# A change to a kernel

A Trainium2 kernel in raw Bass. Each change is traced through the code before it is run; then its result is given, and at the end why.

## The inputs

From the reference program:

~~~python
D_MODEL = 1024
BATCH = 1
SEQ = 1024
DEPTH = 1
DEC_BATCH = 8
DEC_SEQ = 8
PAST_LEN = 512
PAGE_SIZE = 128
DIFF_HEADS = 8
DIFF_HEAD_DIM = 64
DIFF_V_DIM = 2 * DIFF_HEAD_DIM
ROT_DIM = DIFF_HEAD_DIM // 4
ROPE_THETA = 500000.0
Q_BLOCK = 128
RET_HEADS = 4
RET_KEY_DIM = 256
RET_VALUE_DIM = 512
RET_THETA = 10000.0
RET_CHUNK = 128
FFN_HIDDEN = ((8 * D_MODEL // 3 + 255) // 256) * 256
NORM_EPS = 1e-5
NEG_INF = -1e30
DIFF_QK_W = DIFF_HEADS * 2 * DIFF_HEAD_DIM
DIFF_V_W = DIFF_HEADS * DIFF_V_DIM
RET_QK_W = RET_HEADS * RET_KEY_DIM
RET_V_W = RET_HEADS * RET_VALUE_DIM
IN_WIDTHS = (DIFF_QK_W, DIFF_QK_W, DIFF_V_W, RET_QK_W, RET_QK_W, RET_V_W, RET_V_W, D_MODEL, D_MODEL)
IN_W = sum(IN_WIDTHS)
kernel_name = "hybrid_diffattn_retention_decode_step"
F32 = jnp.float32
_drawn_inputs = setup_inputs
def setup_inputs(seed: int = 0) -> dict:
    key = jax.random.key(seed)
    ks = jax.random.split(key, 24)
    n_pages = PAST_LEN // PAGE_SIZE
    n_used = DEC_BATCH * n_pages
    n_phys = n_used + n_used // 4
    page_table = jax.random.permutation(ks[0], n_phys)[:n_used].reshape(DEC_BATCH, n_pages).astype(jnp.int32)
    def nrm(k, shape, scale):
        return scale * jax.random.normal(k, shape, F32)
    return {
        "x_prompt": nrm(ks[1], (BATCH, SEQ, D_MODEL), 1.0),
        "x_sample": nrm(ks[2], (DEC_BATCH, DEC_SEQ, D_MODEL), 1.0),
        "cache_k": nrm(ks[3], (DEPTH, n_phys, PAGE_SIZE, DIFF_HEADS, 2, DIFF_HEAD_DIM), 1.0),
        "cache_v": nrm(ks[4], (DEPTH, n_phys, PAGE_SIZE, DIFF_HEADS, DIFF_V_DIM), 1.0),
        "state_ret": nrm(ks[5], (DEPTH, DEC_BATCH, RET_HEADS, RET_KEY_DIM, RET_VALUE_DIM), 0.5),
        "page_table": page_table,
        "norm_mix_g": 1.0 + nrm(ks[6], (DEPTH, D_MODEL), 0.02),
        "w_in": nrm(ks[7], (DEPTH, D_MODEL, IN_W), D_MODEL ** -0.5),
        "b_gate": nrm(ks[8], (DEPTH, 2 * D_MODEL), 0.02),
        "lambda_q1": nrm(ks[9], (DEPTH, DIFF_HEAD_DIM), 0.1),
        "lambda_k1": nrm(ks[10], (DEPTH, DIFF_HEAD_DIM), 0.1),
        "lambda_q2": nrm(ks[11], (DEPTH, DIFF_HEAD_DIM), 0.1),
        "lambda_k2": nrm(ks[12], (DEPTH, DIFF_HEAD_DIM), 0.1),
        "subln_g": 1.0 + nrm(ks[13], (DEPTH, DIFF_V_DIM), 0.02),
        "w_pa": nrm(ks[14], (DEPTH, DIFF_V_W, D_MODEL), DIFF_V_W ** -0.5),
        "w_pb": nrm(ks[15], (DEPTH, RET_V_W, D_MODEL), RET_V_W ** -0.5),
        "w_o": nrm(ks[16], (DEPTH, D_MODEL, D_MODEL), D_MODEL ** -0.5),
        "norm_ffn_g": 1.0 + nrm(ks[17], (DEPTH, D_MODEL), 0.02),
        "w_gu": nrm(ks[18], (DEPTH, D_MODEL, 2 * FFN_HIDDEN), D_MODEL ** -0.5),
        "w_down": nrm(ks[19], (DEPTH, FFN_HIDDEN, D_MODEL), FFN_HIDDEN ** -0.5),
        "norm_final_g": 1.0 + nrm(ks[20], (D_MODEL,), 0.02),
    }
def setup_inputs(seed=0):
    import zlib
    import numpy as np
    out = dict(_drawn_inputs(seed))
    spreads = {}
    factors = {'b_gate': 8.0,
     'lambda_q1': 8.0,
     'lambda_k1': 8.0,
     'subln_g': 6.538,
     'norm_ffn_g': 4.284,
     'norm_final_g': 2.957}
    for name, (base, spread) in spreads.items():
        noise = np.random.default_rng([zlib.crc32(name.encode()), seed]).standard_normal(out[name].shape)
        drawn = base * np.exp(spread * noise) if base else spread * noise
        out[name] = __import__('jax').numpy.asarray(drawn.astype(out[name].dtype))
    for name, factor in factors.items():
        out[name] = (out[name] * factor).astype(out[name].dtype)
    return out
~~~

## The kernel

This version passes the check below. Parts that the changes do not touch are left out, as marked.

~~~python
import math
from contextlib import ExitStack
import numpy as np
import concourse.bass as bass
from concourse import mybir
F = mybir.dt.float32
R = mybir.dt.float32r
I32 = mybir.dt.int32
BF = mybir.dt.bfloat16
ALU = mybir.AluOpType
ACT = mybir.ActivationFunctionType
AX = mybir.AxisListType
D = 1024
TP = 1024
DB, DS = 8, 8
TS = DB * DS
T = TP + TS
NT = TP // 128 + 1
SAMPLE = NT - 1
KD = D // 128
PAST, PAGE = 512, 128
NPG = PAST // PAGE
N_PHYS = 40
DH, DHD, DV = 8, 64, 128
RH, RK, RV = 4, 256, 512
CH = 128
NC = TP // CH
FFN = 2816
NEG = -1e30
EPS = 1e-5
LAM_INIT = 0.8 - 0.6 * math.exp(-0.3 * 0)
WN = 512
N_TM = 14
N_FM = 8
N_GU = FFN // 256
DOWN_K = [8, 8, 6]
CHUNKS = [(0, 384), (384, 384), (768, 320)]
RING = 6
QA, KA, VA, QR, KR, VR = 0, 1024, 2048, 3072, 4096, 5120
PW = N_TM * WN
G_R, G_A, G_B = 0, 2048, 3072
W_TM, W_FM = 0, N_TM
W_PA = W_FM + N_FM
W_PB = W_PA + 2
W_O = W_PB + 4
W_GU = W_O + 2
W_DN = W_GU + N_GU
N_W = W_DN + 2 * len(DOWN_K)
W_NK = [KD] * W_DN + [k for k in DOWN_K for _ in range(2)]
# ... lines 50 to 56 stand in the diff
V_LAST = ("g0", "h0", "g1", "h1", "g", "h")
S_LAST = ("sig0", "sig1", "sig")
def v_names(n):
    return V_LAST if n == PAIRS - 1 else V_STEPS[plain(n)]
def s_names(n):
    return S_LAST if n == PAIRS - 1 else S_STEPS[plain(n)]
def pair_bank(n, block, c):
    if n == PAIRS - 1:
        return 4 + 2 * c + block if c < 2 else block
    return RING + c if n == 0 and block == 0 and c < 2 else 3 * block + c
def plain(n):
    return n < FRONT or n == PAIRS - 1
def operand(n, name=None):
    return sum(len(OPERANDS[plain(m)]) for m in range(n)) + (OPERANDS[plain(n)].index(name) if name else 0)
def v_step(n, name):
    return len(BY_DVE) + sum(len(v_names(m)) for m in range(n)) + v_names(n).index(name) + 1
def s_step(n, name):
    return sum(len(s_names(m)) for m in range(n)) + s_names(n).index(name) + 1
N_OPERANDS = operand(PAIRS)
DN_PART = [(0, 2), (2, 3), (3, NT)]
LAST_ORDER = [*range(NT - 2), SAMPLE, NT - 2]
def dn_place(w, t):
    return banks_before(w) + (LAST_ORDER.index(t) if w == N_W - 1 else t)
BY_DVE = [5, 6, 7]
PIECES = 2 * KD - len(BY_DVE) - 4
def split_count(w, h):
    if w == 0:
        return 4 * (h + 1) - (len(BY_DVE) if h else 0)
    return KD - len(BY_DVE) + 4 * (h + 1) if w == 1 else PIECES + 2 * w + h + 1
def tile_no(w):
    return w - N_GU if w >= W_DN else w
def rows(t):
    return TS if t == SAMPLE else 128
def banks_before(w):
    n = 0
    for v in range(w):
        if v == W_GU:
            n += 2 * NT
        n += 0 if W_GU <= v < W_DN else NT if v < W_FM or W_O <= v < W_GU or v >= W_DN else 12
    return n + (2 * NT if w == W_GU else 0)
class Count:
    def __init__(self, sem):
        self.sem, self.n, self.i, self.per = sem, 0, None, 0
    def loop(self, i, per):
        self.i, self.per, self.at = i, per, self.n
    def end(self, rounds):
        assert self.n - self.at == self.per, (self.n - self.at, self.per)
        self.n = self.at + self.per * rounds
        self.i = None
    def value(self):
        return self.n if self.i is None else self.i * self.per + self.n
    def done(self, ins):
        ins.then_inc(self.sem, 1)
        self.n += 1
    def wait(self, eng):
        eng.wait_ge(self.sem, self.value())
def hybrid_layer(nc, x_prompt, x_sample, cache_k, cache_v, state_ret, page_table, norm_mix_g, w_in, b_gate,
                 lambda_q1, lambda_k1, lambda_q2, lambda_k2, subln_g, w_pa, w_pb, w_o, norm_ffn_g, w_gu,
                 w_down, norm_final_g, c_ident, c_rope_diff, c_rope_ret, c_causal, c_comb,
                 c_ret, c_ret_new, c_ret_qdec,
                 y_prompt, y_sample, k_prompt, v_prompt, ret_prompt, k_sample, v_sample, ret_sample):
    ctx = ExitStack()
    sb = lambda name, shape, dt=F, st=ctx: st.enter_context(nc.sbuf_tensor(name, shape, dt))
    sem = lambda name: ctx.enter_context(nc.semaphore(name))
    proj = nc.dram_tensor("proj", [T, PW], F).ap()
    gates = nc.dram_tensor("gates", [4 * D, T], F).ap()
    a_t = nc.dram_tensor("a_t", [D, T], F).ap()
    r_t = nc.dram_tensor("r_t", [2 * D, T], F).ap()
    h_t = nc.dram_tensor("h_t", [FFN, T], F).ap()
    ident = sb("ident", [128, 128])
    gain = sb("gain", [128, T])
    rope_diff = sb("rope_diff", [128, NT, 2, 16])
    stage = [sb(f"stage{h}", [128, KD // 2, WN]) for h in range(2)]
    w_h = [sb(f"w_h{s}", [128, KD, WN], R) for s in range(2)]
    w_l = [sb(f"w_l{s}", [128, KD, WN], R) for s in range(2)]
    edge = sb("edge", [128, 3328])
# ... lines 133 to 164 left out
    psum = ctx.enter_context(nc.psum_tensor("psum", [128, 8, 512], F))
# ... lines 166 to 168 left out
    op_split = sem("op_split")
# ... lines 170 to 189 left out
    block = ctx.enter_context(nc.Block())
# ... lines 191 to 236 left out
    def gpsimd_program(pool):
        def split(w, s, nk=KD, used=None, beat=None, done=None, no=None, loaded=None):
            if used is not None:
                pool.wait_ge(bank_full, used)
            if done is not None:
                pool.wait_ge(op_done, done)
            no, loaded = (w, w * 32) if no is None else (no, loaded)
            for h in range(2):
# ... lines 245 to 247 left out
                for a, b in pairs:
                    src = stage[h][:, a - lo:b - lo, :]
                    if beat is not None:
# ... lines 251 to 255 left out
                for a, b in pairs:
                    if beat is not None:
# ... lines 258 to 290 left out
        for n in range(PAIRS):
            for name in OPERANDS[plain(n)]:
# ... lines 293 to 295 left out
        for w in range(W_DN, N_W):
            first = {W_DN: operand(PAIRS - 1), W_DN + 1: N_OPERANDS}
            split(w, w % 2, W_NK[w], used=None if w in first else banks_before(w - 1), done=first.get(w),
                  no=tile_no(w), loaded=32 * W_GU + 64 * N_GU + 32 * (w - W_DN))
    def norm_no(tag, t):
        return LAST_ORDER.index(t) if tag == "final" else t
# ... lines 302 to 329 left out
    def dve_scale_tile(dve, tag, src, t, place=None):
        p, s = rows(t), norm_sems[tag]
        if place is not None and t >= 2:
            dve.wait_ge(bank_full, place(1) + 1)
        nc.vector.scalar_tensor_tensor(scaled_rows(tag, t), src[0:p, t, :], rstd[0:p, t:t + 1], gain[0:p, 0:D], ALU.mult,
                                       ALU.mult).then_inc(s["scaled"], 1)
    def pe_norm_tile(pe, tag, t, place):
        p, (full, free, bank) = rows(t), norm_banks[tag]
        pe.wait_ge(norm_sems[tag]["scaled"], t + 1)
        for b in range(2):
            g = place(b)
# ... lines 341 to 347 left out
    def act_high_tile(act, tag, t, place, xh, xs, bs=range(2)):
        for b in bs:
            g = place(b)
# ... lines 351 to 355 left out
    def dve_low_tile(dve, tag, t, place, xh, xl, xs):
        for b in range(2):
            g = place(b)
# ... lines 359 to 365 left out
    def pe_token_tile(pe, xh, xl, xs, s, split, g, nk=KD, ready=None, ahead=None, behind=None, steps=None, pieces=False,
                      inside=None):
        for t, ks in steps or [(t, range(nk)) for t in range(NT)]:
            count, bank = g(t)
            if ks[0] == 0:
                if ahead is not None:
                    ahead(t)
                pe.wait_ge(bank_free, count + 1)
            for k in ks:
                if inside is not None and (t, k) in inside:
                    pe_norm_tile(pe, "mix", inside[t, k], lambda b: 2 * inside[t, k] + b)
                if t == 0 and pieces and split == 1 and k in BY_DVE:
                    pe.wait_ge(v_done, BY_DVE.index(k) + 1)
                elif t == 0 and (pieces or k % 4 == 0):
                    pe.wait_ge(w_split, split + (k if pieces else k // 4))
                state = ready(t, k) if ready is not None else None
                if state is not None:
# ... lines 383 to 391 left out
            if ks[-1] == nk - 1:
                last.then_inc(bank_full, 1)
                if behind is not None:
                    behind(t)
    def pe_feature_tile(pe, xh, xl, s, split, g, order=range(4), free=None, ready=None, beside=None):
        for j, m in enumerate(order):
# ... lines 398 to 401 left out
            for k in range(KD):
                if beside is not None:
# ... lines 404 to 406 left out
                if j == 0 and ready is not None:
# ... lines 408 to 415 left out
                if free is not None and j == 3 and k < KD - 1:
# ... lines 417 to 424 left out
    def sp_project(sp):
# ... lines 426 to 445 left out
        def store(i, j, t, n_roped, n_raw):
            u = NT * j + t
            if n_roped is not None:
                sp.wait_ge(roped, n_roped)
            if n_raw is not None:
# ... lines 451 to 660 left out
    def x_index(x):
        return X_ORDER.index(x)
# ... lines 663 to 762 left out
    def pe_turn(pe, x):
# ... lines 764 to 769 left out
        else:
            m = X_LOADS.index(x)
# ... lines 772 to 1048 left out
    class Beside:
# ... lines 1050 to 1052 left out
        def to(self, kg):
            while self.at is not None and self.at < kg:
# ... lines 1055 to 1447 left out
    def gate_bank(q):
        return {3 * ROWS - 2: BA, 3 * ROWS - 1: BG}.get(q, BG + q % 2)
# ... lines 1450 to 1785 left out
    def act_gates(act):
# ... lines 1787 to 1830 left out
        def gate_steps():
            for row in range(ROWS):
                for x in range(24):
# ... lines 1834 to 1837 left out
                    if row == ROWS - 1 and x in HIGH_AT:
                        act_refill(act, 0, HIGH_AT.index(x))
# ... lines 1840 to 1884 left out
    def dve_gates(dve):
# ... lines 1886 to 1944 left out
        def gate_steps():
            for row in range(ROWS):
                for x in range(24):
# ... lines 1948 to 1951 left out
                    if row == ROWS - 1 and x in LOW_AT:
                        dve_refill(dve, 0, LOW_AT.index(x))
# ... lines 1954 to 1994 left out
            at = chunk_kg(c)
            beside.to(at + 4)
            if c:
                gated(c - 1)
            new_state(c, 0)
            beside.to(at + 7)
            normalise(c)
            beside.to(at + 9)
            new_state(c, 1)
            beside.to(at + 16)
            if c + 1 < CHB:
                between(c + 1)
        beside.to(math.inf)
        gated(CHB - 1)
        dve_refill(dve, 0, KD - 1)
    def xin(n, width):
        if n < NT:
            return gain[:, 0:width] if n % 2 == 0 else edge[:, T:T + width]
        return edge[:, 0:width] if n % 2 else edge[:, T:T + width]
    h_keep = nc.dram_tensor("h_keep", [T, D], F).ap()
    tails = []
    for kind, dt in (("f", F), ("r", R)):
        st = ExitStack()
        for half in ("high", "low"):
            sb(f"tail_{kind}_{half}", [128, KD * T], F, st)
        tails.append(sb(f"tail_{kind}", [128, KD * 128 + NT * D], dt, st))
        st.close()
    tail_f, tail_r = tails
    READ_BY = {"A11": "c11", "S2": "u2", "A12": "c11", "S3": "u3", "S1": "u4", "A22": "c21", "S4": "c12"}
    def fast_no(n, name):
        return 7 * (n - FRONT) + OPERANDS[False].index(name)
    s1_sum, s2_sum = (gain[:, 512 * i:512 * (i + 1)].rearrange("p (k n) -> p k n", n=128) for i in range(2))
    part_a, part_b = edge[:, 0:HT], edge[:, HT:T]
    def part_c(n):
        return edge[:, T * (1 + n % 2):T * (1 + n % 2) + HT]
    def part_d(n):
        return edge[:, T * (1 + n % 2) + HT:T * (2 + n % 2)]
    def halves(x):
        return x.rearrange("p (c n) -> p c n", c=2)
    def both(n, name):
        bank = 2 * (fast_no(n, name) % 4)
        return psum[:, bank:bank + 2, 0:HC]
    def op_h(o):
        return w_h[0][:, o % SLOTS, :].rearrange("p (k n) -> p k n", n=128)
    def op_l(o):
        return w_l[0][:, o % SLOTS, :].rearrange("p (k n) -> p k n", n=128)
    def op_source(n, name):
        if name in ("S1", "S2"):
            return s1_sum if name == "S1" else s2_sum
        up, h = {"A11": (0, 0), "A12": (0, 1), "A21": (1, 0), "A22": (1, 1), "S3": (1, 0), "S4": (0, 1)}[name]
        return stage[h][:, :, 256 * up + 128 * (n % 2):256 * up + 128 * (n % 2) + 128]
    def t_piece(t, k, low):
        i = 4 * (t - 1) + k
        if low:
            return tail_r[:, 2 * HT + HT * i:2 * HT + HT * (i + 1)]
        if i >= 14:
            return tail_r[:, HT * (i - 14):HT * (i - 13)]
        x = (w_h if i < 7 else w_l)[1][:, :, :].rearrange("p k n -> p (k n)")
        return x[:, HT * (i % 7):HT * (i % 7 + 1)]
    def t_sum(t, k):
        i = 4 * (t - 1) + k
        return tail_f[:, 2 * HT + HT * i:2 * HT + HT * (i + 1)]
    def x_piece(name, k, low):
        if name[0] == "T":
# ... lines 2059 to 2066 stand in the diff
        o = q + SLOTS
        for n in range(PAIRS):
            if operand(n) <= o < operand(n + 1):
                return n, OPERANDS[plain(n)][o - operand(n)]
        return None
    m_source = [edge[:, 0:T], edge[:, T:2 * T], gain[:, :]]
    SG = 2 * T
    G_M, G_O, G_O1 = banks_before(W_PA), banks_before(W_O), banks_before(W_O) + NT
    G_GU, G_DN = banks_before(W_GU), banks_before(W_DN)
    N_MERGE = 3
    UNITS = D // 128
    O1_ORDER = []
    for t in range(NT + 2):
        O1_ORDER += [("O", t)] * (t < NT) + [("N", t - 2, b) for b in range(2) if t >= 2]
    def o1_place(*what):
        return G_O1 + O1_ORDER.index(what)
    xin_loaded = [sem(f"xin_loaded{s}") for s in range(3)]
    xh_ready = sem("xh_ready")
    xt_ready = sem("xt_ready")
    xt_free = sem("xt_free")
    sg_loaded = sem("sg_loaded")
    merged = sem("merged")
    s_done = sem("s_done")
    v_done = sem("v_done")
    sums_ready = sem("sums_ready")
    t_step = sem("t_step")
    h_stored = [sem("h_stored0"), sem("h_stored1")]
    def refill_source(q, n):
        return acc1[:, n % 3 * T:n % 3 * T + T] if q == 0 else m_source[n % 3]
    def sp_refill(sp, q, k):
        n = q * KD + k
        if n >= 3:
            sp.wait_ge(xt_ready, n - 2)
        src = [a_t, r_t[0:D, :], r_t[D:2 * D, :]][q]
        sp.dma_start(refill_source(q, n), src[k * 128:(k + 1) * 128, :]).then_inc(xin_loaded[n % 3], 16)
    def act_refill(act, q, k):
        n = q * KD + k
        if k < KD - 1:
            act.wait_ge(xt_free, q * (KD - 1) + k + 1)
        else:
            act.wait_ge(bank_full, G_M + q * 24)
        if q < N_MERGE:
            act.wait_ge(xin_loaded[n % 3], 16 * (n // 3 + 1))
            nc.scalar.copy(xt_h2[:, k, :], refill_source(q, n)).then_inc(xh_ready, 1)
        else:
            act.wait_ge(merged, (N_MERGE - 1) * UNITS + k + 1)
            nc.scalar.copy(xs_hl2[:, k, 0:TS], m_t[:, k, TP:T])
            nc.scalar.copy(xt_h2[:, k, 0:TP], m_t[:, k, 0:TP]).then_inc(xh_ready, 1)
    def dve_refill(dve, q, k):
        n = q * KD + k
        dve.wait_ge(xh_ready, n + 1)
        if q < N_MERGE:
            nc.vector.tensor_tensor(xt_l2[:, k, :], refill_source(q, n), xt_h2[:, k, :].bitcast(F),
                                    ALU.subtract).then_inc(xt_ready, 1)
        else:
            nc.vector.tensor_tensor(xs_hl2[:, k, TS:2 * TS], m_t[:, k, TP:T], xs_hl2[:, k, 0:TS].bitcast(F), ALU.subtract)
            nc.vector.tensor_tensor(xt_l2[:, k, 0:TP], m_t[:, k, 0:TP], xt_h2[:, k, 0:TP].bitcast(F),
                                    ALU.subtract).then_inc(xt_ready, 1)
    def sp_finish(sp):
        load_w(sp, W_PB)
        for q in range(N_MERGE):
            for f in range(UNITS):
                n = q * UNITS + f
                if n:
# ... lines 2131 to 2158 left out
        for n in range(PAIRS):
            if n + 2 < PAIRS:
# ... lines 2161 to 2163 left out
            if n == PAIRS - 2:
# ... lines 2165 to 2174 left out
        sp.wait_ge(op_split, operand(PAIRS - 1))
# ... lines 2176 to 2178 left out
        sp.wait_ge(op_done, operand(PAIRS - 1))
# ... lines 2180 to 2182 left out
        for s in range(2):
            sp.wait_ge(h_stored[s], 16 * (PAIRS // 2 + (s == 0)))
        for t in range(1, SAMPLE):
            load_h(0, t)
            load_rows(t + 1)
        store_h(PAIRS - 1)
        load_w(sp, W_DN + 1)
        sp.wait_ge(h_stored[1], 16 * (PAIRS // 2 + 1))
        load_h(0, SAMPLE)
        sp.wait_ge(xt_ready, (N_MERGE + 1) * KD + NT)
        sp_load_gain(sp, norm_final_g)
        load_w(sp, W_DN + 2)
        for c in range(1, len(DOWN_K)):
            for t in range(NT):
                load_h(c, t)
                if t == 3:
                    load_w(sp, W_DN + 2 * c + 1)
            if c + 1 < len(DOWN_K):
                load_w(sp, W_DN + 2 * c + 2)
        for t in LAST_ORDER:
            sp.wait_ge(norm_sems["final"]["scaled"], norm_no("final", t) + 1)
            sp.dma_start(token_rows(y_prompt, y_sample, t), h_rows[0:rows(t), t, :]).then_inc(copied, 16)
        for s in range(2):
            sp.wait_ge(a_stored[s], 16 * DH)
        sp.wait_ge(copied, 16 * 4 * NT)
    def pe_finish(pe):
        with pe.Fori(0, N_MERGE) as i:
            for j in range(2):
                pe_feature_tile(pe, xt_h2, xt_l2, j, i * 4 + split_count(W_PA + j, 0),
                                lambda c: (i * 24 + (G_M + 12 * j + c), (G_M + 12 * j + c) % RING),
                                free=xt_free if j else None,
                                ready=None if j else lambda k: (xt_ready, i * KD + (k + 1)))
        pe_token_tile(pe, xt_h2, xt_l2, xs_hl2, 0, split_count(W_O, 0), lambda t: (G_O + t, (G_O + t) % RING),
                      steps=[(t, range(KD - 1)) for t in range(2)] + [(t, [KD - 1]) for t in range(2)]
                      + [(t, range(KD)) for t in range(2, NT)],
                      ready=lambda t, k: (xt_ready, N_MERGE * KD + k + 1) if t == 0 else None)
        def behind(t):
            if t >= 2:
                pe_norm_tile(pe, "ffn", t - 2, lambda b: o1_place("N", t - 2, b))
        pe_token_tile(pe, xt_h2, xt_l2, xs_hl2, 1, split_count(W_O + 1, 0), lambda t: (o1_place("O", t), o1_place("O", t) % RING),
                      behind=behind)
        def plain_pair(n):
            for block, names in enumerate((("A11", "A12"), ("A21", "A22"))):
                if n == 0 and block == 0:
                    first_gate()
                    continue
                if n:
                    pe.wait_ge(v_done, v_step(n - 1, "g" if block == 0 and plain(n - 1) else "h" if plain(n - 1) else "c12"))
                for k in range(KD):
                    o = operand(n, names[k // 4])
                    if k % 4 == 0:
                        pe.wait_ge(op_split, o + 1)
                    for i, (w, x) in enumerate(((op_h, xt_h2), (op_h, xt_l2), (op_l, xt_h2))):
                        for c, (a, width) in enumerate(CHUNKS):
                            last = nc.tensor.matmul(psum[:, pair_bank(n, block, c), 0:width], w(o)[:, k % 4, :], x[:, k, a:a + width],
                                                    start=k == 0 and i == 0, stop=k == KD - 1 and i == 2)
                    if k % 4 == 3:
                        last.then_inc(op_done, 1)
        def product(n, name, x):
            o, no = operand(n, name), fast_no(n, name)
            if no >= 4:
                m, j = divmod(no - 4, 7)
                pe.wait_ge(v_done, v_step(FRONT + m, READ_BY[OPERANDS[False][j]]))
            elif no < 3:
                pe.wait_ge(v_done, v_step(FRONT - 1, "g" if no == 0 else "h"))
            pe.wait_ge(op_split, o + 1)
# ... lines 2249 to 2262 stand in the diff
            product(n, "S1", "T1")
            product(n, "A22", "T4")
            product(n, "S4", "B22")
        def piece(n, block, c, ks):
            a, width = CHUNKS[c]
            for k in ks:
                o = operand(n, (("A11", "A12"), ("A21", "A22"))[block][k // 4])
                if c == 0 and k % 4 == 0:
                    pe.wait_ge(op_split, o + 1)
                for i, (w, x) in enumerate(((op_h, xt_h2), (op_h, xt_l2), (op_l, xt_h2))):
                    last = nc.tensor.matmul(psum[:, pair_bank(n, block, c), 0:width], w(o)[:, k % 4, :], x[:, k, a:a + width],
                                            start=k == 0 and i == 0, stop=k == KD - 1 and i == 2)
            return last
        def first_gate():
            pe.wait_ge(bank_free, RING + o1_place("N", 2, 1) + 1)
            piece(0, 0, 0, range(KD))
            behind(NT)
            pe.wait_ge(bank_free, RING + o1_place("N", 5, 1) + 1)
            piece(0, 0, 1, range(4))
            behind(NT + 1)
            piece(0, 0, 1, range(4, KD))
            pe.wait_ge(bank_free, RING + G_GU)
            for h in range(2):
                piece(0, 0, 2, range(4 * h, 4 * h + 4)).then_inc(op_done, 1)
        def last_pair(n):
            for c, read in enumerate(("u3", "u4", "c21")):
                pe.wait_ge(v_done, v_step(n - 1, read))
                for block in range(2):
                    last = piece(n, block, c, range(KD))
                    if c == 2 or block:
                        last.then_inc(op_done, 1)
        for n in range(PAIRS):
            if n == PAIRS - 1:
                last_pair(n)
            elif plain(n):
                plain_pair(n)
            else:
                fast_pair(n)
        pe.wait_ge(v_done, v_step(PAIRS - 1, "g"))
        def last_pair_read(t):
            if t == 1:
                pe.wait_ge(v_done, v_step(PAIRS - 1, "h"))
        for w in range(W_DN, N_W):
            c, n = divmod(w - W_DN, 2)
            pe_token_tile(pe, xt_h2, xt_l2, xs_hl2, w % 2, split_count(tile_no(w), 0), lambda t: (dn_place(w, t), dn_place(w, t) % RING), DOWN_K[c],
                          steps=[(t, range(DOWN_K[c])) for t in LAST_ORDER] if w == N_W - 1 else None,
                          ahead=last_pair_read if w == W_DN else None,
                          ready=lambda t, k: (xt_ready, (N_MERGE + 1) * KD + c * NT + t + 1) if k == 0 and n == 0 else None)
    def act_half(act, g, n):
        act.wait_ge(bank_full, g + 1)
        nc.scalar.copy(edge[0:TS, 2560:3072], psum[TS:2 * TS, g % RING, :]).then_inc(half_ready, 1)
        act.wait_ge(half_ready, n)
    def act_finish(act):
        for q in range(1, N_MERGE + 1):
            for k in range(KD):
                act_refill(act, q, k)
        act_half(act, G_O + SAMPLE, N_TM + 1)
        def high_operand(q):
            made = op_after(q)
            if made is None:
                return
            n, name = made
            o = q + SLOTS
            if q >= 0:
                act.wait_ge(op_done, q + 1)
            if name[0] == "A":
                act.wait_ge(stage_loaded[n % 2], stage_loads(n))
            else:
                act.wait_ge(sums_ready, 2 * (n - FRONT) + (2 if name == "S4" else 1))
            nc.scalar.copy(op_h(o), op_source(n, name)).then_inc(op_high, 1)
        def high_sums(k):
            act.wait_ge(t_step, 3 * k + 1)
            for t in range(1, 5):
                last = nc.scalar.copy(t_piece(t, k, False), t_sum(t, k))
            last.then_inc(t_step, 1)
        for t in range(NT + 2):
            if t == SAMPLE:
                act.wait_ge(norm_sems["ffn"]["squares"], t)
                act_half(act, o1_place("O", t), N_TM + 2)
            if 1 <= t <= NT:
                act_deviation(act, "ffn", t - 1)
            if t < NT:
                act.wait_ge(bank_free, RING + o1_place("O", t) + 1)
                act_square(act, "ffn", h_rows, t)
            if t >= 2:
                act_high_tile(act, "ffn", t - 2, lambda b: o1_place("N", t - 2, b), xt_h2, xs_hl2)
            if 1 <= t <= SLOTS:
                if t == 1:
                    act.wait_ge(bank_full, G_O + NT)
                high_operand(t - 1 - SLOTS)
        def plain_gate(n):
            act.wait_ge(op_done, operand(n, "A12") + 1)
            if n:
                act.wait_ge(v_done, v_step(n - 1, "h"))
            for c, (a, width) in enumerate(CHUNKS):
                last = nc.scalar.activation(edge[:, a:a + width], psum[:, pair_bank(n, 0, c), 0:width], ACT.Sigmoid)
            last.then_inc(s_done, 1)
        def first_product(n):
            act.wait_ge(op_done, operand(n, "A11") + 1)
            act.wait_ge(v_done, v_step(n - 1, "h" if plain(n - 1) else "g2"))
            nc.scalar.copy(halves(part_a), both(n, "A11")).then_inc(s_done, 1)
        def fast_gate(n):
            act.wait_ge(v_done, v_step(n, "c11"))
            nc.scalar.activation(part_a, part_c(n), ACT.Sigmoid).then_inc(s_done, 1)
        def second_gate(n):
            act.wait_ge(v_done, v_step(n, "c12"))
            nc.scalar.activation(part_a, part_b, ACT.Sigmoid).then_inc(s_done, 1)
        for n in range(PAIRS - 1):
# ... lines 2371 to 2380 stand in the diff
                    fast_gate(n)
                if not plain(n) and name == "S4":
                    second_gate(n)
                high_operand(operand(n, name))
        def high(c, t):
            n, nk = c * NT + t, DOWN_K[c]
            if c == 0:
                act.wait_ge(op_done, operand(PAIRS - 1) + (4 if t > 5 else t // 3 + 1))
            else:
                act.wait_ge(bank_full, banks_before(W_DN + 2 * c - 1) + t + 1)
            act.wait_ge(xin_loaded[n % 2], 16 * (N_MERGE * KD // 3 + n // 2 + 1))
            dst = xs_hl2[:, 0:nk, 0:TS] if t == SAMPLE else xt_h2[:, 0:nk, t * 128:(t + 1) * 128]
            nc.scalar.copy(dst, xin(n, nk * rows(t)).rearrange("p (k n) -> p k n", k=nk)).then_inc(xh_ready, 1)
        act.wait_ge(v_done, v_step(PAIRS - 2, "h"))
        for c, (a, width) in enumerate(CHUNKS):
            act.wait_ge(op_done, operand(PAIRS - 1) + c + 1)
            nc.scalar.activation(edge[:, a:a + width], psum[:, pair_bank(PAIRS - 1, 0, c), 0:width], ACT.Sigmoid).then_inc(s_done, 1)
            for t in range(*DN_PART[c]):
                high(0, t)
        for w in range(W_DN, N_W):
            c, n = divmod(w - W_DN, 2)
            g = banks_before(w)
            if n and c + 1 < len(DOWN_K):
                for t in range(NT - 1):
                    high(c + 1, t)
            if w == N_W - 1:
                for t in range(NT - 2):
                    act.wait_ge(bank_free, RING + g + t + 1)
                    act_square(act, "final", h_rows, t)
                    if t:
                        act_deviation(act, "final", t - 1)
                act.wait_ge(norm_sems["final"]["squares"], NT - 2)
            act_half(act, dn_place(w, SAMPLE), N_TM + 3 + w - W_DN)
            if n and c + 1 < len(DOWN_K):
                high(c + 1, SAMPLE)
        act_deviation(act, "final", LAST_ORDER[-3])
        for t in LAST_ORDER[-2:]:
            act.wait_ge(bank_free, RING + dn_place(N_W - 1, t) + 1)
            act_square(act, "final", h_rows, t)
            act_deviation(act, "final", t)
    def dve_finish(dve):
        dve.wait_ge(state_stored, 16 * RH)
        for q in range(N_MERGE):
            for f in range(UNITS):
                n = q * UNITS + f
                if f == UNITS - 1:
                    for k in range(KD - 1):
                        dve_refill(dve, q + 1, k)
                dve.wait_ge(sg_loaded, 16 * (n + 1))
                for c, (a, width) in enumerate(CHUNKS):
                    g = G_M + 3 * n + c
                    dve.wait_ge(bank_full, g + 1)
                    gate = edge[:, SG + a:SG + a + width]
                    nc.vector.tensor_tensor(gate if q else m_t[:, f, a:a + width], psum[:, g % RING, 0:width], gate,
                                            ALU.mult).then_inc(bank_free, 1)
                if f == UNITS - 1 and q + 1 < N_MERGE:
                    dve_refill(dve, q + 1, KD - 1)
                dve.wait_ge(bank_free, RING + G_M + 3 * (n + 1))
                if q:
                    nc.vector.tensor_tensor(m_t[:, f, :], m_t[:, f, :], edge[:, SG:SG + T], ALU.add).then_inc(merged, 1)
                else:
                    dve.sem_inc(merged, 1)
                if f == UNITS - 1 and q + 1 == N_MERGE:
                    dve_refill(dve, q + 1, KD - 1)
# ... lines 2445 to 2464 left out
        def sum_t(k):
            if k == 0:
                dve.wait_ge(copied, 16 * 3 * NT)
                dve.wait_ge(bank_full, banks_before(W_GU))
            for t, name in ((1, "B11"), (3, "B12"), (4, "B21"), (2, "B22")):
                last = nc.vector.tensor_tensor(t_sum(t, k), x_piece(name, k, False).bitcast(F), x_piece(name, k, True).bitcast(F),
                                               ALU.add)
            dstep.done(last)
            dstep.wait(dve)
            dstep.done(nc.vector.tensor_tensor(t_sum(1, k), t_sum(3, k), t_sum(1, k), ALU.subtract))
            dstep.wait(dve)
            dstep.done(nc.vector.tensor_tensor(t_sum(3, k), t_sum(2, k), t_sum(3, k), ALU.subtract))
            dstep.wait(dve)
            dstep.done(nc.vector.tensor_tensor(t_sum(2, k), t_sum(2, k), t_sum(1, k), ALU.subtract))
            dstep.wait(dve)
            nc.vector.tensor_tensor(t_sum(4, k), t_sum(2, k), t_sum(4, k), ALU.subtract).then_inc(t_step, 1)
        def low_t(k):
            dve.wait_ge(t_step, 3 * k + 2)
            for t in range(1, 5):
                last = nc.vector.tensor_tensor(t_piece(t, k, True), t_sum(t, k), t_piece(t, k, False).bitcast(F), ALU.subtract)
            last.then_inc(t_step, 1)
        def sum_weights(n):
            dve.wait_ge(stage_loaded[n % 2], stage_loads(n))
            if not plain(n - 1):
                dve.wait_ge(op_split, operand(n - 1, "S1") + 1)
                dve.wait_ge(sums_ready, 2 * (n - FRONT))
            a11, a21, a22 = (op_source(n, x) for x in ("A11", "A21", "A22"))
# ... lines 2492 to 2494 left out
            nc.vector.tensor_tensor(a21, a11, a21, ALU.subtract).then_inc(sums_ready, 1)
        def last_sum(n):
            dve.wait_ge(op_split, operand(n, "A12") + 1)
            a12 = op_source(n, "A12")
            dve.wait_ge(sums_ready, 2 * (n - FRONT) + 1)
            nc.vector.tensor_tensor(a12, a12, s2_sum, ALU.subtract).then_inc(sums_ready, 1)
        def plain_steps(n, name):
            if name == "A12":
                dve.wait_ge(s_done, s_step(n, "sig"))
                for c, (a, width) in enumerate(CHUNKS):
                    last = nc.vector.tensor_tensor(edge[:, a:a + width], psum[:, pair_bank(n, 0, c), 0:width], edge[:, a:a + width],
                                                   ALU.mult)
                last.then_inc(v_done, 1)
            if name == "A22":
                dve.wait_ge(op_done, operand(n, "A22") + 1)
                dve.wait_ge(h_stored[n % 2], 16 * (1 + n // 2))
                dve.wait_ge(v_done, v_step(n, "g"))
                h = edge[:, T * (1 + n % 2):T * (2 + n % 2)]
                for c, (a, width) in enumerate(CHUNKS):
                    last = nc.vector.tensor_tensor(h[:, a:a + width], psum[:, pair_bank(n, 1, c), 0:width], edge[:, a:a + width],
                                                   ALU.mult)
                last.then_inc(v_done, 1)
        def fast_steps(n, name):
            a, b, c, d = part_a, part_b, part_c(n), part_d(n)
            if name == "S2":
                dve.wait_ge(op_done, operand(n, "S2") + 1)
                dve.wait_ge(s_done, s_step(n, "p1"))
                dve.wait_ge(v_done, v_step(n - 1, "h"))
                nc.vector.tensor_tensor(halves(b), both(n, "S2"), halves(a), ALU.add).then_inc(v_done, 1)
            if name == "A12":
                dve.wait_ge(op_done, operand(n, "A12") + 1)
                dve.wait_ge(h_stored[n % 2], 16 * (1 + n // 2))
                nc.vector.tensor_tensor(halves(c), both(n, "A12"), halves(a), ALU.add).then_inc(v_done, 1)
                dve.wait_ge(s_done, s_step(n, "sig"))
                nc.vector.tensor_tensor(c, c, a, ALU.mult).then_inc(v_done, 1)
            if name == "S3":
                dve.wait_ge(op_done, operand(n, "S3") + 1)
                dve.wait_ge(v_done, v_step(n, "g"))
                nc.vector.tensor_tensor(halves(a), both(n, "S3"), halves(b), ALU.add).then_inc(v_done, 1)
            if name == "S1":
                dve.wait_ge(op_done, operand(n, "S1") + 1)
                dve.wait_ge(v_done, v_step(n, "u3"))
                nc.vector.tensor_tensor(halves(d), both(n, "S1"), halves(a), ALU.add).then_inc(v_done, 1)
                nc.vector.tensor_tensor(halves(b), both(n, "S1"), halves(b), ALU.add).then_inc(v_done, 1)
            if name == "A22":
                dve.wait_ge(op_done, operand(n, "A22") + 1)
                dve.wait_ge(v_done, v_step(n, "c22"))
                nc.vector.tensor_tensor(halves(a), halves(a), both(n, "A22"), ALU.subtract).then_inc(v_done, 1)
                dve.wait_ge(v_done, v_step(n, "c21"))
                nc.vector.tensor_tensor(c, c, a, ALU.mult).then_inc(v_done, 1)
            if name == "S4":
                dve.wait_ge(op_done, operand(n, "S4") + 1)
                dve.wait_ge(v_done, v_step(n, "u4"))
                nc.vector.tensor_tensor(halves(b), both(n, "S4"), halves(b), ALU.add).then_inc(v_done, 1)
                dve.wait_ge(s_done, s_step(n, "sig2"))
                nc.vector.tensor_tensor(b, b, a, ALU.mult).then_inc(v_done, 1)
                dve.wait_ge(v_done, v_step(n, "g2"))
                nc.vector.tensor_tensor(d, d, b, ALU.mult).then_inc(v_done, 1)
        for n in range(PAIRS - 1):
            for name in OPERANDS[plain(n)]:
                (plain_steps if plain(n) else fast_steps)(n, name)
                made = op_after(operand(n, name))
                if made is not None and made[1] == "S2":
                    sum_weights(made[0])
# ... lines 2559 to 2568 stand in the diff
            src = xin(n, nk * rows(t)).rearrange("p (k n) -> p k n", k=nk)
            if t == SAMPLE:
                dst, high = xs_hl2[:, 0:nk, TS:2 * TS], xs_hl2[:, 0:nk, 0:TS]
            else:
                dst, high = xt_l2[:, 0:nk, t * 128:(t + 1) * 128], xt_h2[:, 0:nk, t * 128:(t + 1) * 128]
            nc.vector.tensor_tensor(dst, src, high.bitcast(F), ALU.subtract).then_inc(xt_ready, 1)
        n = PAIRS - 1
        h = edge[:, T * (1 + n % 2):T * (2 + n % 2)]
        dve.wait_ge(h_stored[n % 2], 16 * (1 + n // 2))
        for c, (a, width) in enumerate(CHUNKS):
            dve.wait_ge(s_done, s_step(n, S_LAST[c]))
            nc.vector.tensor_tensor(edge[:, a:a + width], psum[:, pair_bank(n, 0, c), 0:width], edge[:, a:a + width],
                                    ALU.mult).then_inc(v_done, 1)
            dve.wait_ge(op_done, operand(n) + (c + 1 if c < 2 else 4))
            dve.wait_ge(v_done, v_step(n, V_LAST[2 * c]))
            nc.vector.tensor_tensor(h[:, a:a + width], psum[:, pair_bank(n, 1, c), 0:width], edge[:, a:a + width],
                                    ALU.mult).then_inc(v_done, 1)
            if c < 2:
                for t in range(*DN_PART[c]):
                    low(0, t)
        for w in range(W_DN, N_W):
            c, n = divmod(w - W_DN, 2)
            for t in LAST_ORDER if w == N_W - 1 else range(NT):
                if c == 0 and n == 0 and t + 3 < NT:
                    low(0, t + 3)
                if w == W_DN:
                    dve.wait_ge(x_loaded[x_group(t)], 3 * X_GROUPS[x_group(t)] * 16)
                add_rows(t, n, dn_place(w, t), N_TM + 3 + w - W_DN)
                if n and c + 1 < len(DOWN_K):
                    low(c + 1, t)
                if w == N_W - 1:
                    if t == 0:
                        dve.wait_ge(gain_loaded, 48)
                    if norm_no("final", t):
                        finish_rows(dve, LAST_ORDER[norm_no("final", t) - 1])
        finish_rows(dve, LAST_ORDER[-1])
    def finish_rows(dve, t):
        dve_rstd(dve, "final", t)
        h = h_rows[0:rows(t), t, :]
        nc.vector.scalar_tensor_tensor(h, h, rstd[0:rows(t), t:t + 1], gain[0:rows(t), 0:D], ALU.mult,
                                       ALU.mult).then_inc(norm_sems["final"]["scaled"], 1)
    @block.gpsimd
    def _(pool):
        gpsimd_program(pool)
    @block.sync
    def _(sp):
        sp_project(sp)
        sp_finish(sp)
    @block.tensor
    def _(pe):
        pe_project(pe)
        pe_finish(pe)
    @block.scalar
    def _(act):
        act_project(act)
        act_finish(act)
    @block.vector
    def _(dve):
        dve_project(dve)
        dve_finish(dve)
    ctx.close()
def tables():
    f = np.float32
    pos = np.concatenate([np.arange(TP), np.tile(np.arange(DS) + PAST, DB)]).astype(f)
    pad = np.concatenate([pos, np.zeros(NT * 128 - T, f)])
# ... lines 2634 to 2691 left out
~~~

## The check

Each version is built for the chip and then run in the instruction-level simulator with its race detector on. The run must end, and the outputs must be finite and agree with the reference within bounds. A version can fail by a data race, a semaphore race, a deadlock, NaN or inf, wrong values, a read of memory that it has not written, or a refusal by the build. The simulator fills memory that was never written with NaN and refuses most reads of bytes that still belong to an earlier tile.

## Change 1, to the kernel above

~~~diff
--- before.py
+++ after.py
@@ -50,7 +50,7 @@
 PAIRS = FFN // 128
 HT, HC = T // 2, T // 4
 SLOTS = KD
-FRONT = 3
+FRONT = 2
 OPERANDS = {True: ("A11", "A12", "A21", "A22"), False: ("A11", "S2", "A12", "S3", "S1", "A22", "S4")}
 V_STEPS = {True: ("g", "h"), False: ("u2", "c11", "g", "u3", "c22", "u4", "c21", "h1", "c12", "g2", "h")}
 S_STEPS = {True: ("sig",), False: ("p1", "sig", "sig2")}
@@ -2059,8 +2059,7 @@
             return t_piece(int(name[1]), k, low)
         kb, half = k + 4 * (name[1] == "2"), name[2] == "2"
         return (xt_l2 if low else xt_h2)[:, kb, HT * half:HT * (half + 1)]
-    T_SUM_AT = {(0, "g"): 0, (0, "h"): 1, (1, "g"): 2, (1, "h"): 3}
-    T_LOW_AT = {(0, "h"): 0, (1, "g"): 1, (1, "h"): 2, (2, "g"): 3}
+    T_AT = {(0, "g"): [None], (0, "h"): [0], (1, "g"): [1, 2], (1, "h"): [3]}
     def stage_loads(n):
         return W_GU * 32 + 64 * (n // 2 + 1)
     def op_after(q):
@@ -2249,14 +2248,14 @@
             for c in range(2):
                 at = slice(HC * c, HC * (c + 1))
                 for k in range(4):
+                    if c == 0 and n == FRONT and x == "T2":
+                        pe.wait_ge(t_step, 3 * k + 3)
                     for i, (w, low) in enumerate(((op_h, False), (op_h, True), (op_l, False))):
                         last = nc.tensor.matmul(psum[:, 2 * (no % 4) + c, 0:HC], w(o)[:, k, :], x_piece(x, k, low)[:, at],
                                                 start=k == 0 and i == 0, stop=k == 3 and i == 2)
             last.then_inc(op_done, 1)
         def fast_pair(n):
             product(n, "A11", "B11")
-            if n == FRONT:
-                pe.wait_ge(t_step, 12)
             product(n, "S2", "T2")
             product(n, "A12", "B21")
             product(n, "S3", "T3")
@@ -2371,10 +2370,12 @@
             for name in OPERANDS[plain(n)]:
                 if plain(n) and name == "A12":
                     plain_gate(n)
-                    if (n, "g") in T_LOW_AT:
-                        high_sums(T_LOW_AT[n, "g"])
-                if plain(n) and name == "A22" and (n, "h") in T_LOW_AT:
-                    high_sums(T_LOW_AT[n, "h"])
+                    for k in T_AT.get((n, "g"), []):
+                        if k is not None:
+                            high_sums(k)
+                if plain(n) and name == "A22":
+                    for k in T_AT.get((n, "h"), []):
+                        high_sums(k)
                 if not plain(n) and name == "A11":
                     first_product(n)
                 if not plain(n) and name == "A12":
@@ -2559,10 +2560,11 @@
                 if made is not None and made[1] == "S4":
                     last_sum(made[0])
                 place = (n, {"A12": "g", "A22": "h"}.get(name)) if plain(n) else None
-                if place in T_LOW_AT:
-                    low_t(T_LOW_AT[place])
-                if place in T_SUM_AT:
-                    sum_t(T_SUM_AT[place])
+                for k in T_AT.get(place, []):
+                    if k is not None:
+                        low_t(k)
+                    if k != 3:
+                        sum_t(0 if k is None else k + 1)
         def low(c, t):
             n, nk = c * NT + t, DOWN_K[c]
             dve.wait_ge(xh_ready, (N_MERGE + 1) * KD + n + 1)
~~~

### Trace

1. The hunks.
- Hunk 1: `FRONT` goes from 3 to 2, so pair 2 becomes a fast pair. This moves `plain`, `operand`, `v_step`, `s_step`, `fast_no`, the `sums_ready` counts and the PSUM banks of `both`.
- Hunk 2: `T_SUM_AT` and `T_LOW_AT` merge into `T_AT`.
- Hunk 3: PE waits `t_step >= 3*k+3` per k in the T2 product of pair `FRONT`.
- Hunk 3 also: the wait `t_step >= 12` in `fast_pair` goes.
- Hunk 4: ACT calls `high_sums` from `T_AT`.
- Hunk 5: DVE calls `low_t` and `sum_t` from `T_AT`.

2. The `t_step` chain.
- DVE: (0,g) `sum_t(0)`; (0,h) `low_t(0)`, `sum_t(1)`; (1,g) `low_t(1)`, `sum_t(2)`, `low_t(2)`, `sum_t(3)`; (1,h) `low_t(3)`.
- ACT: (0,h) `high_sums(0)`; (1,g) `high_sums(1)`, `high_sums(2)`; (1,h) `high_sums(3)`.
- Values: `sum_t(k)` gives 3k+1, `high_sums(k)` waits 3k+1 and gives 3k+2, `low_t(k)` waits 3k+2 and gives 3k+3. The total is 12.
- Could `sum_t(k+1)` increment before `low_t(k)`? They follow each other on the DVE, with `dstep.wait` between the increments. The old code had the same adjacency at (0,h): low 0, then sum 1. Each threshold has one increment that reaches it.

3. Deadlock inside that chain? At (0,h) ACT reaches `high_sums(0)` after `high_operand(0..2)`, which need `op_done` 1 to 3. PE needs only `op_split` and `bank_free` for those in pair 0. At (1,g) ACT runs `plain_gate(1)`, then `high_sums(1)` (needs 4, from DVE (0,h)), then `high_sums(2)` (needs 7). DVE runs g(1), which needs sig(1), issued before both. Then `low_t(1)`, `sum_t(2)` gives 7, `low_t(2)` waits 8. The two alternate without a cycle.

4. Look-ahead of operands with `SLOTS` = 8. Now `operand(1)`=4 and `operand(2)`=8. Pair 2 holds A11=8, S2=9, A12=10, S3=11, S1=12, A22=13, S4=14. Pair 3 starts at 15, with S2=16 and S4=21.
- `op_after(q)` is operand q+8. At q=1, (0,"A12"), ACT makes S2 of pair 2 and waits `sums_ready >= 1`.
- DVE at the same place runs g(0), then `sum_weights(2)`, then `sum_t(0)`. `sum_weights(2)` waits `stage_loaded[0] >= stage_loads(2)` and skips the `op_split` wait, since pair 1 is plain.
- At q=6, (1,"A21"), ACT makes S4 of pair 2 and waits `sums_ready >= 2`. DVE `last_sum(2)` follows `sum_t(3)` and waits `op_split >= 11`. Operand 10 was copied at q=2, so the wait can be met. ACT has issued `high_sums(2)` earlier, so DVE gets there.
- The stage load of pair 2 is needed by ACT at q=0 for A11 in both versions. The load lines (2161 to 2163) and the low split on GpSimd are left out.

5. Who owns `gain` when `sum_weights` first writes it? `s1_sum, s2_sum` are `gain[:, 0:512]` and `gain[:, 512:1024]`. The writes lie in lines 2492 to 2494, left out.
- The latest earlier readers are `dve_scale_tile` for "ffn", on the DVE, and `refill_source` through `m_source[2]`.
- Old: S2 of pair 3 was operand 13, so q=5, (1,"A12"). New: q=1, (0,"A12").
- Before it, DVE waits `s_done >= sig(0)`. ACT gives that after `op_done >= 2`. PE gives that in `first_gate` after `behind(NT + 1)`, where `pe_norm_tile` waits `scaled >= 9`. So every scale read is complete. The refills lie before W_O. This closes through that semaphore chain.

6. `sum_t(0)` stays at (0,g), with its `copied` and `bank_full` waits unchanged. `high_sums(k)` writes `w_h[1]`, `w_l[1]` and `tail_r`, and comes after `sum_t(0)` through `t_step`. The high pieces with i>=14 sit in `tail_r[0:2*HT]`, below the sums at `2*HT`. Each low piece overwrites its own sum in place, after ACT has read it (3k+2). Earlier timing of k=2 and 3 touches no bytes with another reader than those `sum_t(0)` already waited for.

7. The PE wait on the pieces. In `product(2,"S2","T2")` at c=0, each k waits 3k+3 before the matmuls that read `t_piece(2,k,·)`. `low_t(k)` increments on its last instruction, t=4, after writing t=1..4. At k=3 the wait is 12. c=1, and T3, T1, T4, come later on the PE queue behind that wait. Does 12 depend on PE work behind the wait? `low_t(3)` needs `high_sums(3)` at ACT (1,"A22"). Before it ACT needs `op_done >= 7` (q=6) and `sums_ready >= 2`, both before pair 2's S2. DVE needs `op_done >= 8` for h(1). No cycle.

8. PSUM banks at the seam. `fast_no(2,·)` runs 0..6, with banks `2*(no%4)`: A11 0-1, S2 2-3, A12 4-5, S3 6-7, S1 0-1.
- Pair 1 uses banks 0-2 (block 0) and 3-5 (block 1).
- no=0 waits `v_step(1,"g")`, after ACT's sigmoid and DVE's read of 0-2.
- no=1 and 2 wait `v_step(1,"h")`, which frees 3-5.
- no=3 has no wait. Banks 6-7 were last used by pair 0 block 0 (`RING + c`), read by g(0). PE waited g(1) at no=0, which comes after g(0).
- no>=4 uses `divmod(no - 4, 7)` relative to `FRONT`, so it follows the shift.

9. The far end. There are now 19 fast pairs (2..20) instead of 18, so the last pair's bank phase changes. `fast_no(20,"A11")` was 119 (mod 4 = 3) and is now 126 (mod 4 = 2).
- Old banks of pair 20: A11 6-7, S2 0-1, A12 2-3, S3 4-5, S1 6-7, A22 0-1, S4 2-3.
- New banks: A11 4-5, S2 6-7, A12 0-1, S3 2-3, S1 4-5, A22 6-7, S4 0-1.
- `last_pair(21)` has `pair_bank` = `4 + 2*c + block` for c<2, else `block`. So c=0 writes 4,5, c=1 writes 6,7 and c=2 writes 0,1. Its waits are fixed: `("u3", "u4", "c21")`.
- These match the old phase: u3 reads S3 (4-5), u4 reads S1 (6-7), c21 reads A22 (0-1).

10. Does the new phase hold? At c=0 PE waits only `v_step(20,"u3")` and writes banks 4 and 5 with `start=True`. These now hold S1 of pair 20, read by `both(n,"S1")` in c22 and u4, which come after u3 in `V_STEPS`. PE has no later `v_done` wait before it. The largest earlier one is for S4 (no=132), where `divmod(128,7)` = (18,2) gives "A12" and so c11 of pair 20. The wait `op_split >= o+1` does not follow c22 or u4 by any printed line: operand 141 is made at q=133, (20,"A21" slot S1−3) early in pair 20. Correction: `operand(20)`=134 and `operand(21)`=141, so q=133 is S4 of pair 19, earlier still.
- c=1 writes 6-7 after u4, but c21 reads A22 there later.
- c=2 writes 0-1 after c21, but c12 reads S4 there later.
All three writes lack an order against a DVE read. The Trainium skill, "PSUM — Partial Sum Buffer", states that a TensorE write and a VectorE read on one bank × quadrant collide without arbitration and must be guarded by semaphore.

11. Weighing. The `t_step` chain, the `gain` reuse and the seam at pair 2 close. The shift of the bank phase by one fast pair leaves `last_pair` waiting on the wrong readers. The missing order exists on every schedule. The first instance is the matmul into bank 4 against c22 and u4 of pair 20. Wrong values could follow, but the race detector should report the unordered PSUM accesses first. The forecast is a data race.

Verdict before the run: it fails with a data race (chance of passing: 4 in 100).

### Result

The version failed with a data race.

~~~text
PsumBankConflict: PSUM bank conflict (core 0): PE WRITE(psum) and the earlier DVE READ(psum) both use PSUM bank 4, partitions 0-31, and nothing orders them: the earlier instruction is DVE instruction #2325 and engine PE is only synchronized with DVE instructions through #2323.
Prior Instruction I-27698 : DVE TensorTensor out=[dt.float32@edge_set+544:[[3328, 128], [1, 544]]] in=[dt.float32@psum_set+2048:[[4096, 128], [512, 2], [1, 272]], dt.float32@edge_set+544:[[3328, 128], [1, 544]]] op=AluOpType.add  update:S[v_done]++1
Current Instruction I-17540 :  PE Matmult wait:S[op_split]>=142 out=[dt.float32@psum_set+2048:[[4096, 128], [1, 384]]] in=[dt.float32r@xt_h2_set:[[8704, 128], [1, 384]], dt.float32r@w_h0_set+2560:[[4096, 128], [1, 128]]] start_tensor_calc=True stop_tensor_calc=False tile_size=(128, 128) tile_position=(0, 0) 
~~~

## Trying a fix

Step 10 found this. DVE instruction #2325, which adds `edge` columns from 544 to banks 4 and 5, is u4 of pair 20. PE, at `op_split` 142, writes bank 4 for pair 21, synchronized only through #2323, u3. `last_pair` needs the readers of S1, A22 and S4.

~~~diff
--- before.py
+++ after.py
@@ -2285,5 +2285,5 @@
                 piece(0, 0, 2, range(4 * h, 4 * h + 4)).then_inc(op_done, 1)
         def last_pair(n):
-            for c, read in enumerate(("u3", "u4", "c21")):
+            for c, read in enumerate(("u4", "c21", "c12")):
                 pe.wait_ge(v_done, v_step(n - 1, read))
                 for block in range(2):
~~~

Waiting for u4 frees banks 4 and 5, c21 frees 6 and 7, and c12 frees 0 and 1, each before `last_pair` writes them. All three steps need only products that PE issued earlier, so no cycle appears. `pair_bank` stays, so the down projection still finds banks 0 and 1 behind its g and h waits. The remaining risk is a second fault at the new seam, in the left-out stage loads or low splits; it seems small. Chance of passing: 85 in 100.

The patched version passed the check.

The run confirms that u4, c21 and c12 order these accesses in the simulator; the patched version was not run on a chip. The patch cures the fault: pair 21 may start only after u4, its second chunk only after c21, its third only after c12, which adds S4. Bank expression and waits stay hand-matched, so a change of `FRONT` that shifts the bank phase again means mending them. "need only products that PE issued earlier" is false: all three steps also follow DVE waits on `s_done` and `h_stored`.

## Why change 1 failed

What protected the original was the match between `4 + 2 * c + block if c < 2 else block` and the bank phase at `FRONT = 3`: `fast_no(20, "S3")` was 122, bank `2 * (122 % 4)` = 4, so each wait named the last reader of the banks written next.

The rule comes from the Trainium skill, "PSUM — Partial Sum Buffer": TensorE and VectorE on one bank × quadrant at once raise `PSUM_COLLISION`, and colliding reads return wrong data. A chip could be harmed too, since the `start` matmul can also overwrite S1 before it is read (not run).

The trace in hindsight. Steps 9 and 10 decided it. The message shows the first conflict of step 10; the two further ones (6-7 against c21, 0-1 against c12) were never reported, but the patched version orders them too, by moving all three waits. Step 4 rested on left-out stage loads and the GpSimd split, step 5 on the left-out writes to `gain`; the patched version keeps those hunks and passes, which settles them for the simulator. Two statements were false without touching the verdict. Step 3 says PE needs only `op_split` and `bank_free` in pair 0, but `first_gate` also waits on `scaled` through `behind`, as step 5 itself notes. Step 10 first places q=133 in pair 20 and then corrects this to S4 of pair 19.

To carry over. When a change alters how many products pass through a PSUM rotation such as `2 * (fast_no % 4)`, recompute the banks at the end of the rotation. Check every hard-coded bank of the next phase against the reader that its wait names.
